# Single 256-column PSUM accumulation for the split-float32r matmuls, direct evacuation, and a re-laid constant pool

A Trainium2 kernel in Tile, reviewed for correctness before it was run.

## The reference

~~~python
import math
import jax, jax.numpy as jnp
from jax import lax
import numpy as np
D_MODEL = 2048
BATCH = 1
SEQ = 256
DEPTH = 2
N_MIXERS = 2
N_HEADS = 16
HEAD_DIM = D_MODEL // N_HEADS
DILATED_GROUPS = ((128, 1), (512, 4), (2048, 16))
N_GROUPS = len(DILATED_GROUPS)
D_FF = 5632
CONV_W = 3
NORM_EPS = 1e-5
ALIBI_MAX = 8.0
NEG_INF = -1e30
kernel_name = "hybrid_shortconv_dilated_alibi_encoder"
def alibi_slopes(n_heads):
    return jnp.asarray(2.0 ** (-ALIBI_MAX * np.arange(1, n_heads + 1) / n_heads), dtype=jnp.float32)
def rmsnorm(x, g):
    xf = x.astype(jnp.float32)
    y = xf * lax.rsqrt(jnp.mean(xf * xf, axis=-1, keepdims=True) + NORM_EPS)
    return (y * g.astype(jnp.float32)).astype(x.dtype)
def dwconv3(u, w, b):
    up = jnp.pad(u, ((0, 0), (1, 1), (0, 0)))
    return up[:, :-2] * w[0] + up[:, 1:-1] * w[1] + up[:, 2:] * w[2] + b
def short_conv_mixer(h, w_in, conv_w, conv_b, w_out):
    z = h @ w_in
    u, gate_b, gate_c = jnp.split(z, 3, axis=-1)
    y = gate_b * dwconv3(gate_c * u, conv_w, conv_b)
    return y @ w_out
def to_strided(x, d):
    B, S = x.shape[:2]
    rest = x.shape[2:]
    y = x.reshape((B, S // d, d) + rest)
    y = jnp.swapaxes(y, 1, 2)
    return y.reshape((B * d, S // d) + rest)
def from_strided(y, d, B):
    N, L = y.shape[:2]
    rest = y.shape[2:]
    z = y.reshape((B, d, L) + rest)
    z = jnp.swapaxes(z, 1, 2)
    return z.reshape((B, L * d) + rest)
def banded_attention(q, k, v, slopes, dil, half):
    N, L, H, Dh = q.shape
    blk = half
    nb = -(-L // blk)
    Lp = nb * blk
    qb = jnp.pad(q, ((0, 0), (0, Lp - L), (0, 0), (0, 0))).reshape(N, nb, blk, H, Dh)
    kp = jnp.pad(k, ((0, 0), (blk, Lp - L + blk), (0, 0), (0, 0))).reshape(N, nb + 2, blk, H, Dh)
    vp = jnp.pad(v, ((0, 0), (blk, Lp - L + blk), (0, 0), (0, 0))).reshape(N, nb + 2, blk, H, Dh)
    kw = jnp.concatenate([kp[:, :-2], kp[:, 1:-1], kp[:, 2:]], axis=2)
    vw = jnp.concatenate([vp[:, :-2], vp[:, 1:-1], vp[:, 2:]], axis=2)
    qi = jnp.arange(Lp).reshape(nb, blk)
    kj = jnp.arange(nb)[:, None] * blk + jnp.arange(3 * blk)[None, :] - blk
    delta = jnp.abs(kj[:, None, :] - qi[:, :, None])
    valid = (delta <= half) & ((kj >= 0) & (kj < L))[:, None, :]
    s = jnp.einsum('nbqhd,nbkhd->nbhqk', qb, kw).astype(jnp.float32) * (Dh ** -0.5)
    bias = -slopes[None, :, None, None] * (dil * delta).astype(jnp.float32)[:, None, :, :]
    s = jnp.where(valid[:, None, :, :][None], s + bias[None], NEG_INF)
    m = jnp.max(s, axis=-1, keepdims=True)
    p = jnp.exp(s - m)
    den = jnp.sum(p, axis=-1)
    o = jnp.einsum('nbhqk,nbkhd->nbqhd', p, vw.astype(jnp.float32))
    den_t = jnp.swapaxes(den, 2, 3)
    o = o / den_t[..., None]
    lse = jnp.swapaxes(m[..., 0], 2, 3) + jnp.log(den_t)
    return o.reshape(N, Lp, H, Dh)[:, :L], lse.reshape(N, Lp, H)[:, :L]
def dilated_attention_mixer(h, w_qkv, w_out):
    B, S, D = h.shape
    qkv = (h @ w_qkv).reshape(B, S, N_GROUPS, 3, N_HEADS, HEAD_DIM)
    slopes = alibi_slopes(N_HEADS)
    outs, lses = [], []
    for g, (window, dil) in enumerate(DILATED_GROUPS):
        half = (window // 2) // dil
        q = to_strided(qkv[:, :, g, 0], dil)
        k = to_strided(qkv[:, :, g, 1], dil)
        v = to_strided(qkv[:, :, g, 2], dil)
        o, lse = banded_attention(q, k, v, slopes, dil, half)
        outs.append(from_strided(o, dil, B))
        lses.append(from_strided(lse, dil, B))
    wts = jax.nn.softmax(jnp.stack(lses, axis=0), axis=0)
    o = jnp.sum(wts[..., None] * jnp.stack(outs, axis=0), axis=0)
    return o.reshape(B, S, D).astype(h.dtype) @ w_out
def conv_ffn(h, w_up, conv_w, conv_b, w_down):
    u = dwconv3(h @ w_up, conv_w, conv_b)
    a, b = jnp.split(u, 2, axis=-1)
    return (jax.nn.silu(a) * b) @ w_down
def setup_inputs(seed: int = 0) -> dict:
    key = jax.random.key(seed)
    ks = jax.random.split(key, 16)
    D, F = D_MODEL, D_FF
    n_a = (DEPTH + N_MIXERS - 1) // N_MIXERS
    n_b = DEPTH // N_MIXERS
    nrm = lambda k, shape, s: jax.random.normal(k, shape, jnp.float32) * s
    return {
        "x": nrm(ks[0], (BATCH, SEQ, D), 1.0),
        "mix_norm_g": 1.0 + nrm(ks[1], (DEPTH, D), 0.02),
        "ffn_norm_g": 1.0 + nrm(ks[2], (DEPTH, D), 0.02),
        "final_norm_g": 1.0 + nrm(ks[3], (D,), 0.02),
        "sc_w_in": nrm(ks[4], (n_a, D, 3 * D), D ** -0.5),
        "sc_conv_w": nrm(ks[5], (n_a, CONV_W, D), CONV_W ** -0.5),
        "sc_conv_b": nrm(ks[6], (n_a, D), 0.01),
        "sc_w_out": nrm(ks[7], (n_a, D, D), D ** -0.5),
        "attn_w_qkv": nrm(ks[8], (n_b, D, N_GROUPS * 3 * N_HEADS * HEAD_DIM), D ** -0.5),
        "attn_w_out": nrm(ks[9], (n_b, N_HEADS * HEAD_DIM, D), (N_HEADS * HEAD_DIM) ** -0.5),
        "ffn_w_up": nrm(ks[10], (DEPTH, D, 2 * F), D ** -0.5),
        "ffn_conv_w": nrm(ks[11], (DEPTH, CONV_W, 2 * F), CONV_W ** -0.5),
        "ffn_conv_b": nrm(ks[12], (DEPTH, 2 * F), 0.01),
        "ffn_w_down": nrm(ks[13], (DEPTH, F, D), F ** -0.5),
    }
def reference(x, mix_norm_g, ffn_norm_g, final_norm_g, sc_w_in, sc_conv_w, sc_conv_b, sc_w_out,
              attn_w_qkv, attn_w_out, ffn_w_up, ffn_conv_w, ffn_conv_b, ffn_w_down):
    for i in range(DEPTH):
        h = rmsnorm(x, mix_norm_g[i])
        j = i // N_MIXERS
        if i % N_MIXERS == 0:
            x = x + short_conv_mixer(h, sc_w_in[j], sc_conv_w[j], sc_conv_b[j], sc_w_out[j])
        else:
            x = x + dilated_attention_mixer(h, attn_w_qkv[j], attn_w_out[j])
        h = rmsnorm(x, ffn_norm_g[i])
        x = x + conv_ffn(h, ffn_w_up[i], ffn_conv_w[i], ffn_conv_b[i], ffn_w_down[i])
    return rmsnorm(x, final_norm_g)
_drawn_inputs = setup_inputs
def setup_inputs(seed=0):
    import zlib
    import numpy as np
    out = dict(_drawn_inputs(seed))
    spreads = {}
    factors = {'ffn_norm_g': 3.462, 'final_norm_g': 2.944, 'sc_conv_b': 6.7, 'ffn_conv_b': 7.172}
    for name, (base, spread) in spreads.items():
        noise = np.random.default_rng([zlib.crc32(name.encode()), seed]).standard_normal(out[name].shape)
        drawn = base * np.exp(spread * noise) if base else spread * noise
        out[name] = __import__('jax').numpy.asarray(drawn.astype(out[name].dtype))
    for name, factor in factors.items():
        out[name] = (out[name] * factor).astype(out[name].dtype)
    return out
~~~

## The kernel before

This version passed the check below.

~~~python
from collections import deque
from contextlib import ExitStack
import numpy as np
import concourse.bass as bass
import concourse.tile as tile
from concourse import mybir
from concourse._compat import with_exitstack
F32 = mybir.dt.float32
F32R = mybir.dt.float32r
AF = mybir.ActivationFunctionType
ALU = mybir.AluOpType
AX = mybir.AxisListType
P = 128
T = 256
D = 2048
KT = D // P
FF = 5632
NF = FF // P
CH = 11
NCH = NF // CH
H = 16
G = 3
EPS = 1e-5
ALIBI_MAX = 8.0
SLOPES = [float(v) for v in (2.0 ** (-ALIBI_MAX * np.arange(1, H + 1) / H)).astype(np.float32)]
RAW = 4
QSCALE = float(P) ** -0.5
@with_exitstack
def encoder_kernel(ctx: ExitStack, tc: tile.TileContext, xT, gs, scw, fcw, dist, w_first, w_in, w_so, w_v, w_qk, w_ao, w_up, w_dn, out):
    nc = tc.nc
    pe, dve, act = nc.tensor, nc.vector, nc.scalar
    cp = ctx.enter_context(tc.tile_pool(name="const", bufs=1))
    wp = ctx.enter_context(tc.tile_pool(name="weights", bufs=1))
    tp = ctx.enter_context(tc.tile_pool(name="temps", bufs=2))
    pp = ctx.enter_context(tc.tile_pool(name="psum", bufs=4, space=bass.MemoryType.PSUM))
    x = cp.tile([P, KT, T], F32, name="x")
    h = cp.tile([P, KT, 2 * T], F32R, name="h")
    g_sb = cp.tile([P, 5, KT], F32, name="g_sb")
    scw_sb = cp.tile([P, KT, 4], F32, name="scw_sb")
    fcw_sb = cp.tile([P, 2, 2 * NF, 4], F32, name="fcw_sb")
    ones = cp.tile([P, P], F32, name="ones")
    ident = cp.tile([P, P], F32, name="ident")
    acc = cp.tile([P, T], F32, name="acc")
    rr = cp.tile([P, T], F32, name="rr")
    eps = cp.tile([P, 2], F32, name="eps")
    rc = cp.tile([P, 2], F32, name="rc")
    dve.memset(ones, 1.0)
    dve.memset(eps, EPS)
    act.activation(rc, eps, AF.Sqrt)
    nc.sync.dma_start(g_sb, gs)
    nc.gpsimd.memset(ident, 0.0)
    nc.gpsimd.affine_select(
        out=ident, in_=ident, compare_op=ALU.not_equal, fill=1.0, base=0, pattern=[[-1, P]], channel_multiplier=1
    )
    def f32(ap):
        return ap.bitcast(F32)
    def split(hi, lo, src):
        ins = act.copy(hi, src)
        dve.tensor_sub(lo, src, f32(hi))
        return ins
    def load_w(src, n):
        raw = wp.tile([P, KT, P], F32, name="raw", tag="raw", bufs=RAW)
        nc.sync.dma_start(raw[:, :n, :], src)
        parts = []
        for k0 in range(0, n, 8):
            m = min(8, n - k0)
            w2 = wp.tile([P, 2, 8, P], F32R, name="w2", tag="w2", bufs=4)
            split(w2[:, 0, :m, :], w2[:, 1, :m, :], raw[:, k0 : k0 + m, :])
            parts += [(w2, k) for k in range(m)]
        return parts
    def mm1(ps, w, a, start, stop):
        pe.matmul(ps, w[:, 0, :], a, start=start, stop=False)
        return pe.matmul(ps[:, :T], w[:, 1, :], a[:, :T], start=False, stop=stop)
    def mm(ps, parts, a, ks):
        n = len(parts)
        ks = list(ks)
        while ks:
            w2 = parts[ks[0]][0]
            now = [k for k in ks if parts[k][0] is w2]
            ks = ks[len(now) :]
            for k in now:
                pe.matmul(ps, w2[:, 0, parts[k][1], :], a[:, k, :], start=k == 0, stop=False)
            for k in now:
                ins = pe.matmul(ps[:, :T], w2[:, 1, parts[k][1], :], a[:, k, :T], start=False, stop=k == n - 1)
        return ins
    def new_ps():
        return pp.tile([P, 2 * T], F32, name="ps", tag="ps", bufs=4)
    def gathered(ps, tag):
        tmp = tp.tile([P, T], F32, name="tmp", tag="tmp")
        act.copy(tmp, ps[:, T:])
        e = tp.tile([P, T], F32, name="e", tag=tag)
        dve.tensor_add(e, ps[:, :T], tmp)
        return e
    def scaled(ps, tag, r, e=None):
        g = gathered(ps, tag)
        if e is None:
            e = g
        dve.tensor_mul(e, g, r)
        return e
    def conv(c, e, w):
        act.activation(c, e, AF.Identity, bias=w[:, 3:4], scale=w[:, 1:2])
        dve.scalar_tensor_tensor(c[:, 1:], e[:, : T - 1], w[:, 0:1], c[:, 1:], op0=ALU.mult, op1=ALU.add)
        dve.scalar_tensor_tensor(c[:, : T - 1], e[:, 1:], w[:, 2:3], c[:, : T - 1], op0=ALU.mult, op1=ALU.add)
    def times_g(j, norm, halves):
        g = g_sb[:, norm, j : j + 1]
        hi, lo, s = h[:, j, :T], h[:, j, T:], x[:, j, :]
        if halves:
            hi, lo = (v.rearrange("p (i m) -> p i m", i=2) for v in (hi, lo))
            s = s.rearrange("p (m i) -> p i m", i=2)
        act.mul(hi, s, g)
        dve.scalar_tensor_tensor(lo, s, g, f32(hi), op0=ALU.mult, op1=ALU.subtract)
    def squares(j):
        if j == 0:
            act.square(acc, x[:, j, :])
        else:
            sq = tp.tile([P, T], F32, name="sq", tag="sq")
            act.square(sq, x[:, j, :])
            dve.tensor_add(acc, acc, sq)
    def ready(j, norm, halves):
        times_g(j, norm, halves)
        squares(j)
    def newton(r, v, t, whole=True):
        dve.tensor_mul(t, r, r)
        dve.tensor_mul(t, t, v)
        dve.tensor_scalar(t, t, -0.5, 1.5, op0=ALU.mult, op1=ALU.add)
        if whole:
            dve.tensor_mul(r, r, t)
    def rms():
        ps = pp.tile([P, 2 * T], F32, name="stat", tag="s", bufs=2)
        pe.matmul(ps[:, :T], ones, acc, start=True, stop=True)
        v = tp.tile([P, T], F32, name="v", tag="tmp")
        dve.tensor_scalar(v, ps[:, :T], 1.0 / D, EPS, op0=ALU.mult, op1=ALU.add)
        sd = tp.tile([P, T], F32, name="sd", tag="sq")
        act.activation(sd, v, AF.Sqrt)
        dve.reciprocal(rr, sd)
        newton(rr, v, tp.tile([P, T], F32, name="t", tag="sq"))
    def add_to_x(ps, j):
        e = gathered(ps, "e0")
        dve.tensor_add(x[:, j, :], x[:, j, :], e)
    def short_conv():
        with tc.tile_pool(name="sc", bufs=1) as sp:
            y = sp.tile([P, KT, 2 * T], F32R, name="y")
            def gate(j, es):
                u, c, b = es
                dve.tensor_mul(u, u, c)
                cv = sp.tile([P, T], F32, name="cv", tag="cv", bufs=2)
                conv(cv, u, scw_sb[:, j, :])
                dve.tensor_mul(b, b, cv)
                split(y[:, j, :T], y[:, j, T:], b)
            pss = [new_ps() for _ in range(3)]
            k0 = 0
            for n in (1, 1, 2, 2, 3, 3, 2, 1, 1):
                ks = slice(k0, k0 + n)
                nc.sync.dma_start(x[:, ks, :], xT[:, ks, :])
                raw = sp.tile([P, 3, 3 * P], F32, name="raw3", tag="raw3", bufs=3)
                nc.sync.dma_start(raw[:, :n, :], w_first[:, ks, :])
                for k in range(k0, k0 + n):
                    times_g(k, 0, False)
                w2 = sp.tile([P, 2, 3, 3 * P], F32R, name="w2s", tag="w2s", bufs=2)
                ins = split(w2[:, 0, :n, :], w2[:, 1, :n, :], raw[:, :n, :])
                for part in range(3):
                    for k in range(k0, k0 + n):
                        w = w2[:, :, k - k0, part * P : (part + 1) * P]
                        mm1(pss[part], w, h[:, k, :], k == 0, k == KT - 1)
                k0 += n
            nc.sync.dma_start(scw_sb, scw)
            for j in range(1, KT):
                es = []
                for part in range(3):
                    w = load_w(w_in[3 * j + part - 3], KT)
                    if j == 1 and part == 0:
                        first = [gathered(ps, f"e{part}") for part, ps in enumerate(pss)]
                        with tc.issue_after(ins.ins):
                            for k in range(KT):
                                squares(k)
                    ps = new_ps()
                    ins = mm(ps, w, h, range(KT))
                    if j == 1 and part == 1:
                        with tc.issue_after(ins.ins):
                            rms()
                        for e in first:
                            dve.tensor_mul(e, e, rr)
                        gate(0, first)
                        nc.sync.dma_start(fcw_sb, fcw)
                    if j == 1 and part == 0:
                        es.append(gathered(ps, "e0"))
                        continue
                    if j == 1 and part == 1:
                        dve.tensor_mul(es[0], es[0], rr)
                    es.append(scaled(ps, f"e{part}", rr))
                gate(j, es)
            for j in range(KT):
                w = load_w(w_so[j], KT)
                ps = new_ps()
                mm(ps, w, y, range(KT))
                add_to_x(ps, j)
                ready(j, 1, False)
    def last(ps, parts, a, j):
        xj = x[:, j, :]
        for k in range(CH):
            w2, i = parts[k]
            pe.matmul(ps[:, :T], w2[:, 0, i, :], a[:, k, T:], start=k == 0, stop=False)
            pe.matmul(ps[:, :T], w2[:, 1, i, :], a[:, k, :T], start=False, stop=False)
            pe.matmul(ps[:, :T], w2[:, 0, i, :], a[:, k, :T], start=False, stop=k == CH - 1)
        dve.tensor_add(xj, xj, ps[:, :T])
        if j < KT - 1:
            squares(j)
            act.mul(xj, xj, g_sb[:, 4, j : j + 1])
            return
        sq = tp.tile([P, T], F32, name="sq", tag="sq")
        act.square(sq, xj)
        st = pp.tile([P, 2 * T], F32, name="stat", tag="s", bufs=2)
        for n, src in enumerate((acc, sq)):
            for i in range(2):
                pe.matmul(
                    st[:, i : i + 1], src[:, i * P : (i + 1) * P], ones[:, 0:1], start=n == 0 and i == 0, stop=n == 1 and i == 1
                )
        dve.tensor_scalar_mul(xj, xj, g_sb[:, 4, j : j + 1])
        v = tp.tile([P, 2], F32, name="v", tag="m")
        dve.tensor_scalar(v, st[:, :2], 1.0 / D, EPS, op0=ALU.mult, op1=ALU.add)
        act.activation(rc, st[:, :2], AF.Sqrt, bias=eps[:, 0:1], scale=1.0 / D)
        dve.reciprocal(rc, rc)
        t = tp.tile([P, 2], F32, name="t", tag="den")
        newton(rc, v, t, False)
        dg = tp.tile([P, T], F32, name="dg", tag="e0")
        for i in range(2):
            dve.tensor_scalar(
                dg[:, i * P : (i + 1) * P], ident, rc[:, i : i + 1], t[:, i : i + 1], op0=ALU.mult, op1=ALU.mult
            )
        rb = pp.tile([P, 2 * T], F32, name="rb", tag="s", bufs=2)
        pe.matmul(rb[:, :T], ones, dg, start=True, stop=True)
        k0 = 0
        for n in (1, 2, 3, 4, 4, 2):
            ks = slice(k0, k0 + n)
            dve.tensor_mul(x[:, ks, :], x[:, ks, :], rb[:, :T].rearrange("p (a t) -> p a t", a=1).broadcast_to((P, n, T)))
            nc.sync.dma_start(out[:, ks, :], x[:, ks, :])
            k0 += n
    def ffn(l, nxt, halves):
        with tc.tile_pool(name=f"ff{l}", bufs=1) as sp:
            def up(c):
                a = sp.tile([P, CH, 2 * T], F32R, name="a", tag="a", bufs=2)
                for i in range(CH):
                    f = c * CH + i
                    cs = []
                    for part in range(2):
                        w = load_w(w_up[l, 2 * f + part], KT)
                        ps = new_ps()
                        mm(ps, w, h, range(KT))
                        if f == 0 and part == 0:
                            rms()
                        e = scaled(ps, f"e{part}", rr)
                        cv = sp.tile([P, T], F32, name="cv", tag=f"cv{part}", bufs=2)
                        conv(cv, e, fcw_sb[:, l, part * NF + f, :])
                        if part == 0:
                            act.activation(cv, cv, AF.Silu)
                        cs.append(cv)
                    dve.tensor_mul(cs[0], cs[0], cs[1])
                    split(a[:, i, :T], a[:, i, T:], cs[0])
                return a
            def down(c, a):
                for j in range(KT):
                    w = load_w(w_dn[l, c, j], CH)
                    ps = new_ps()
                    if c == NCH - 1 and nxt == 4:
                        last(ps, w, a, j)
                        continue
                    mm(ps, w, a, range(CH))
                    add_to_x(ps, j)
                    if c == NCH - 1:
                        ready(j, nxt, halves)
            a = up(0)
            for c in range(1, NCH):
                b = up(c)
                down(c - 1, a)
                a = b
            if nxt == 4:
                warm = tp.tile([P, 2], F32, name="warm", tag="den")
                act.activation(warm, f32(a[:, CH - 1, :2]), AF.Sqrt, bias=eps[:, 0:1], scale=0.0)
            down(NCH - 1, a)
    def attention():
        with tc.tile_pool(name="att", bufs=1) as sp:
            o = sp.tile([P, H, 2 * T], F32R, name="o")
            ds = sp.tile([P, 2, 2 * T], F32, name="ds")
            act.dma_start(ds, dist)
            rp = sp.tile([P, T], F32, name="rp")
            rq = sp.tile([P, T], F32, name="rq")
            vs = {}
            heads = {}
            tasks = deque()
            def norms():
                rms()
                dve.tensor_copy(rp.rearrange("p (i m) -> p i m", i=2), rr.rearrange("p (m i) -> p i m", i=2))
                dve.tensor_scalar_mul(rq, rp, QSCALE)
                for i in range(2):
                    ps = pp.tile([P, 2 * T], F32, name="stat", tag="s", bufs=2)
                    pe.transpose(ps[:, :P], rp[:, i * P : (i + 1) * P], ident)
                    dve.tensor_copy(rc[:, i : i + 1], ps[:, 0:1])
            def v_unit(hp, g):
                first = hp == 0 and g == 0
                if g == 0:
                    v = sp.tile([P, 2, 2, T], F32R, name="v", tag="v0", bufs=2)
                else:
                    v = sp.tile([P, 2, T], F32, name="v", tag=f"v{g}", bufs=2)
                ps = [new_ps(), new_ps()]
                for k0 in range(0, KT, 8):
                    raw = wp.tile([P, 8, T], F32, name="rawv", tag="raw", bufs=RAW)
                    nc.sync.dma_start(raw, w_v[3 * hp + g, :, k0 * T : (k0 + 8) * T])
                    for k1 in range(k0, k0 + 8, 4):
                        w2 = wp.tile([P, 4, 2, T], F32R, name="w2v", tag="w2", bufs=4)
                        split(w2[:, :, 0, :], w2[:, :, 1, :], raw[:, k1 - k0 : k1 - k0 + 4, :])
                        for k in range(k1, k1 + 4):
                            for i in range(2):
                                pe.matmul(ps[i], h[:, k, i * P : (i + 1) * P], w2[:, k - k1, :, :], start=k == 0, stop=False)
                        for k in range(k1, k1 + 4):
                            for i in range(2):
                                pe.matmul(
                                    ps[i][:, :T], h[:, k, T + i * P : T + (i + 1) * P], w2[:, k - k1, 0, :],
                                    start=False, stop=k == KT - 1,
                                )
                if first:
                    norms()
                for i in range(2):
                    tmp = tp.tile([P, T], F32, name="tmp", tag="tmp")
                    act.mul(tmp, ps[i][:, T:], rc[:, i : i + 1])
                    e = tp.tile([P, T], F32, name="e", tag="e0") if g == 0 else v[:, i, :]
                    dve.scalar_tensor_tensor(e, ps[i][:, :T], rc[:, i : i + 1], tmp, op0=ALU.mult, op1=ALU.add)
                    if g == 0:
                        split(v[:, i, 0, :], v[:, i, 1, :], e)
                vs[hp, g] = v
            def qk_unit(hd, g, part):
                w = load_w(w_qk[(hd * G + g) * 2 + part], KT)
                ps = new_ps()
                mm(ps, w, h, range(KT))
                r = rp if part else rq
                if g == 0:
                    e = scaled(ps, "e1", r)
                    t = sp.tile([P, 2 * T], F32R, name="qk", tag=f"qk{part}", bufs=2)
                    split(t[:, :T], t[:, T:], e)
                else:
                    t = sp.tile([P, T], F32, name="qkf", tag=f"qkf{part}", bufs=3)
                    scaled(ps, "e1", r, t)
                heads[hd, g, part] = t
            def mm3(out, l, lc, r, rc_, start, stop):
                lh, ll = l[:, lc], l[:, lc.start + T : lc.stop + T]
                rh, rl = r[:, rc_], r[:, rc_.start + T : rc_.stop + T]
                pe.matmul(out, lh, rh, start=start, stop=False)
                pe.matmul(out, lh, rl, start=False, stop=False)
                pe.matmul(out, ll, rh, start=False, stop=stop)
            def scores(hd, g):
                q, k = heads.pop((hd, g, 0)), heads.pop((hd, g, 1))
                if g == 0:
                    heads[hd] = [pp.tile([P, 2 * T], F32, name="s", tag="s", bufs=2) for _ in range(2)]
                for i in range(2):
                    s = heads[hd][i]
                    c = slice(i * P, (i + 1) * P)
                    if g == 0:
                        mm3(s[:, :T], q, c, k, slice(0, T), True, True)
                    else:
                        pe.matmul(s[:, T + (g - 1) * P : T + g * P], q[:, c], k[:, c], start=True, stop=True)
            def softmax(hd, i):
                s = heads[hd][i]
                b = sp.tile([P, 2 * T], F32, name="b", tag="b", bufs=2)
                dve.scalar_tensor_tensor(b, ds[:, i, :], -SLOPES[hd], s, op0=ALU.mult, op1=ALU.add)
                m = tp.tile([P, 1], F32, name="m", tag="m")
                dve.tensor_reduce(m, b, axis=AX.X, op=ALU.max, negate=True)
                den = tp.tile([P, 1], F32, name="den", tag="den")
                act.activation(b, b, AF.Exp, bias=m, accum_out=den)
                inv = tp.tile([P, 1], F32, name="inv", tag="inv")
                dve.reciprocal(inv, den)
                dve.tensor_scalar_mul(b, b, inv)
                heads[hd, "p", i] = b
            def transposes(hd, i):
                b = heads.pop((hd, "p", i))
                pt = pp.tile([P, 4, P], F32, name="pt", tag="pt", bufs=1)
                for n in range(4):
                    pe.transpose(pt[:, n, :], b[:, n * P : (n + 1) * P], ident)
                if i == 0:
                    heads[hd, "t"] = (
                        sp.tile([P, 2, 2, T], F32R, name="pT", tag="pT", bufs=1),
                        sp.tile([P, 2, T], F32, name="pF", tag="pF", bufs=1),
                    )
                t, tf = heads[hd, "t"]
                c = slice(i * P, (i + 1) * P)
                split(t[:, 0, :, c], t[:, 1, :, c], pt[:, 0:2, :])
                act.copy(tf[:, :, c], pt[:, 2:4, :])
            def pv(hd):
                t, tf = heads.pop((hd, "t"))
                c = slice((hd % 2) * P, (hd % 2 + 1) * P)
                ot = pp.tile([P, T], F32, name="ot", tag="ot", bufs=1)
                v = vs[hd // 2, 0]
                for j in range(2):
                    for vi, ti in ((0, 0), (0, 1), (1, 0)):
                        pe.matmul(ot, v[:, j, vi, c], t[:, ti, j, :], start=j == vi == ti == 0, stop=False)
                for g in (1, 2):
                    v = vs[hd // 2, g]
                    for i in range(2):
                        q = slice(i * P, (i + 1) * P)
                        pe.matmul(ot[:, q], v[:, i, c], tf[:, g - 1, q], start=False, stop=g == 2 and i == 1)
                hi, lo = (o[:, hd, z : z + T].rearrange("p (m i) -> p i m", i=2) for z in (0, T))
                src = ot.rearrange("p (i m) -> p i m", i=2)
                act.copy(hi, src)
                dve.tensor_sub(lo, src, f32(hi))
            def step(n=1):
                for _ in range(n):
                    if tasks:
                        tasks.popleft()()
            for hp in range(H // 2):
                for g in range(G):
                    v_unit(hp, g)
                    step()
                for hd in (2 * hp, 2 * hp + 1):
                    for g in range(G):
                        qk_unit(hd, g, 0)
                        step()
                        qk_unit(hd, g, 1)
                        step()
                        tasks.append(lambda hd=hd, g=g: scores(hd, g))
                    tasks.append(lambda hd=hd: (softmax(hd, 0), softmax(hd, 1)))
                    tasks.append(lambda hd=hd: transposes(hd, 0))
                    tasks.append(lambda hd=hd: transposes(hd, 1))
                    tasks.append(lambda hd=hd: pv(hd))
            first = []
            for j in range(2):
                w = load_w(w_ao[j], KT)
                ps = new_ps()
                mm(ps, w, o, range(KT - 1))
                step(3)
                first.append((ps, w))
            while tasks:
                step()
            for j in range(KT):
                if j < 2:
                    ps, w = first[j]
                    mm(ps, w, o, range(KT - 1, KT))
                else:
                    w = load_w(w_ao[j], KT)
                    ps = new_ps()
                    mm(ps, w, o, range(KT))
                add_to_x(ps, j)
                ready(j, 3, False)
    short_conv()
    ffn(0, 2, True)
    attention()
    ffn(1, 4, False)
def distances():
    big = np.float32(1e33)
    r = np.arange(P)
    out = np.full((P, 2, 2 * T), big, np.float32)
    for i in range(2):
        tq = (2 * r + i)[:, None]
        tk = np.concatenate([2 * r, 2 * r + 1])[None, :]
        d = np.abs(tq - tk)
        out[:, i, :T] = np.where(d <= 64, d, big)
        tk = (2 * r + i)[None, :]
        d = np.abs(tq - tk)
        for n, (dil, half) in enumerate(((4, 64), (16, 64))):
            out[:, i, T + n * P : T + (n + 1) * P] = np.where((d % dil == 0) & (d // dil <= half), d, big)
    return out
def kernel(x, mix_norm_g, ffn_norm_g, final_norm_g, sc_w_in, sc_conv_w, sc_conv_b, sc_w_out,
           attn_w_qkv, attn_w_out, ffn_w_up, ffn_conv_w, ffn_conv_b, ffn_w_down):
    import concourse.bacc as bacc
    from concourse.bass_utils import run_bass_kernel_spmd
    def arr(a):
        return np.asarray(a)
    def con(a):
        return np.ascontiguousarray(a)
    def tiles(w):
        w = arr(w)
        *b, k, n = w.shape
        w = w.reshape(*b, k // P, P, n // P, P)
        nb = len(b)
        w = w.transpose(*range(nb), nb + 2, nb + 1, nb, nb + 3)
        return w.reshape(*b, n // P, P, k // P * P)
    def vec(v):
        v = arr(v)
        v = v.reshape(*v.shape[:-1], v.shape[-1] // P, P)
        return np.moveaxis(v, -1, 0)
    xT = con(arr(x)[0].T.reshape(KT, P, T).transpose(1, 0, 2))
    gs = con(np.stack(
        [vec(arr(mix_norm_g)[0]), vec(arr(ffn_norm_g)[0]), vec(arr(mix_norm_g)[1]), vec(arr(ffn_norm_g)[1]), vec(final_norm_g)],
        axis=1))
    scw = con(np.concatenate([vec(arr(sc_conv_w)[0]), vec(sc_conv_b)], axis=1).transpose(0, 2, 1))
    fcw = con(np.concatenate([vec(ffn_conv_w), vec(ffn_conv_b)[:, :, None, :]], axis=2).transpose(0, 1, 3, 2))
    w_in = tiles(arr(sc_w_in)[0]).reshape(3, KT, P, KT * P)
    w_in = con(w_in[[0, 2, 1]].transpose(1, 0, 2, 3)).reshape(3 * KT, P, KT * P)
    w_first = con(w_in[:3].reshape(3, P, KT, P).transpose(1, 2, 0, 3)).reshape(P, KT, 3 * P)
    w_so = con(tiles(arr(sc_w_out)[0]))
    qkv = arr(attn_w_qkv)[0].reshape(KT, P, G, 3, H, P)
    w_qk = con(qkv[:, :, :, :2].transpose(4, 2, 3, 1, 0, 5)).reshape(H * G * 2, P, KT * P)
    w_v = con(qkv[:, :, :, 2].reshape(KT, P, G, H // 2, 2 * P).transpose(3, 2, 1, 0, 4)).reshape(H // 2 * G, P, KT * 2 * P)
    w_ao = con(tiles(arr(attn_w_out)[0]))
    w_up = tiles(ffn_w_up).reshape(2, 2, NF, P, KT * P)
    w_up = con(w_up.transpose(0, 2, 1, 3, 4)).reshape(2, 2 * NF, P, KT * P)
    w_dn = arr(ffn_w_down).reshape(2, NCH, CH, P, KT, P)
    w_dn = con(w_dn.transpose(0, 1, 4, 3, 2, 5)).reshape(2, NCH, KT, P, CH * P)
    named = dict(xT=xT, gs=gs, scw=scw, fcw=fcw, dist=distances(), w_first=w_first, w_in=w_in[3:], w_so=w_so, w_v=w_v, w_qk=w_qk,
                 w_ao=w_ao, w_up=w_up, w_dn=w_dn)
    nc = bacc.Bacc("TRN2", target_bir_lowering=False, num_devices=1)
    arrays, args = {}, {}
    for name, a in named.items():
        arrays[f"in_{name}"] = a
        args[name] = nc.dram_tensor(f"in_{name}", a.shape, mybir.dt.from_np(a.dtype), kind="ExternalInput").ap()
    args["out"] = nc.dram_tensor("out_y", (P, KT, T), F32, kind="ExternalOutput").ap()
    with tile.TileContext(nc) as tc:
        encoder_kernel(tc, **args)
    r = run_bass_kernel_spmd(nc, [arrays], core_ids=[0])
    y = np.asarray(r.results[0]["out_y"])
    return con(y.transpose(1, 0, 2).reshape(D, T).T)[None]
~~~

## The change

Each weight and activation is split into a float32r high and low part, and the product is hi·hi + hi·lo + lo·hi. The earlier version kept hi·lo in the right half of a PSUM tile and joined the halves with a ScalarE copy and a VectorE add. This version accumulates all three products into one 256-column region, so each result is read from PSUM by a single instruction: a multiply by the norm factor, an add into `x`, or a plain or scaled copy. The constant pool is reordered and a few small pads are added to shift SBUF addresses.

~~~diff
--- before.py
+++ after.py
@@ -23,8 +23,9 @@
 EPS = 1e-5
 ALIBI_MAX = 8.0
 SLOPES = [float(v) for v in (2.0 ** (-ALIBI_MAX * np.arange(1, H + 1) / H)).astype(np.float32)]
 RAW = 4
+TPAD = 16
 QSCALE = float(P) ** -0.5
 @with_exitstack
 def encoder_kernel(ctx: ExitStack, tc: tile.TileContext, xT, gs, scw, fcw, dist, w_first, w_in, w_so, w_v, w_qk, w_ao, w_up, w_dn, out):
     nc = tc.nc
@@ -32,22 +33,22 @@
     cp = ctx.enter_context(tc.tile_pool(name="const", bufs=1))
     wp = ctx.enter_context(tc.tile_pool(name="weights", bufs=1))
     tp = ctx.enter_context(tc.tile_pool(name="temps", bufs=2))
     pp = ctx.enter_context(tc.tile_pool(name="psum", bufs=4, space=bass.MemoryType.PSUM))
+    g_sb = cp.tile([P, 5, KT], F32, name="g_sb")
+    eps = cp.tile([P, 2], F32, name="eps")
+    rc = cp.tile([P, 24], F32, name="rc")
     x = cp.tile([P, KT, T], F32, name="x")
     h = cp.tile([P, KT, 2 * T], F32R, name="h")
-    g_sb = cp.tile([P, 5, KT], F32, name="g_sb")
     scw_sb = cp.tile([P, KT, 4], F32, name="scw_sb")
     fcw_sb = cp.tile([P, 2, 2 * NF, 4], F32, name="fcw_sb")
     ones = cp.tile([P, P], F32, name="ones")
     ident = cp.tile([P, P], F32, name="ident")
     acc = cp.tile([P, T], F32, name="acc")
-    rr = cp.tile([P, T], F32, name="rr")
-    eps = cp.tile([P, 2], F32, name="eps")
-    rc = cp.tile([P, 2], F32, name="rc")
+    rr = cp.tile([P, T + 48], F32, name="rr")[:, :T]
     dve.memset(ones, 1.0)
     dve.memset(eps, EPS)
-    act.activation(rc, eps, AF.Sqrt)
+    act.activation(rc[:, :2], eps, AF.Sqrt)
     nc.sync.dma_start(g_sb, gs)
     nc.gpsimd.memset(ident, 0.0)
     nc.gpsimd.affine_select(
         out=ident, in_=ident, compare_op=ALU.not_equal, fill=1.0, base=0, pattern=[[-1, P]], channel_multiplier=1
@@ -68,35 +69,32 @@
             split(w2[:, 0, :m, :], w2[:, 1, :m, :], raw[:, k0 : k0 + m, :])
             parts += [(w2, k) for k in range(m)]
         return parts
     def mm1(ps, w, a, start, stop):
-        pe.matmul(ps, w[:, 0, :], a, start=start, stop=False)
-        return pe.matmul(ps[:, :T], w[:, 1, :], a[:, :T], start=False, stop=stop)
+        pe.matmul(ps, w[:, 0, :], a[:, :T], start=start, stop=False)
+        pe.matmul(ps, w[:, 0, :], a[:, T:], start=False, stop=False)
+        return pe.matmul(ps, w[:, 1, :], a[:, :T], start=False, stop=stop)
     def mm(ps, parts, a, ks):
         n = len(parts)
         ks = list(ks)
         while ks:
             w2 = parts[ks[0]][0]
             now = [k for k in ks if parts[k][0] is w2]
             ks = ks[len(now) :]
             for k in now:
-                pe.matmul(ps, w2[:, 0, parts[k][1], :], a[:, k, :], start=k == 0, stop=False)
+                pe.matmul(ps, w2[:, 0, parts[k][1], :], a[:, k, :T], start=k == 0, stop=False)
             for k in now:
-                ins = pe.matmul(ps[:, :T], w2[:, 1, parts[k][1], :], a[:, k, :T], start=False, stop=k == n - 1)
+                pe.matmul(ps, w2[:, 0, parts[k][1], :], a[:, k, T:], start=False, stop=False)
+            for k in now:
+                ins = pe.matmul(ps, w2[:, 1, parts[k][1], :], a[:, k, :T], start=False, stop=k == n - 1)
         return ins
+    tp.tile([P, TPAD], F32, name="padt", tag="padt", bufs=1)
     def new_ps():
-        return pp.tile([P, 2 * T], F32, name="ps", tag="ps", bufs=4)
-    def gathered(ps, tag):
-        tmp = tp.tile([P, T], F32, name="tmp", tag="tmp")
-        act.copy(tmp, ps[:, T:])
-        e = tp.tile([P, T], F32, name="e", tag=tag)
-        dve.tensor_add(e, ps[:, :T], tmp)
-        return e
+        return pp.tile([P, 2 * T], F32, name="ps", tag="ps", bufs=4)[:, :T]
     def scaled(ps, tag, r, e=None):
-        g = gathered(ps, tag)
         if e is None:
-            e = g
-        dve.tensor_mul(e, g, r)
+            e = tp.tile([P, T], F32, name="e", tag=tag)
+        dve.tensor_mul(e, ps, r)
         return e
     def conv(c, e, w):
         act.activation(c, e, AF.Identity, bias=w[:, 3:4], scale=w[:, 1:2])
         dve.scalar_tensor_tensor(c[:, 1:], e[:, : T - 1], w[:, 0:1], c[:, 1:], op0=ALU.mult, op1=ALU.add)
@@ -134,10 +132,9 @@
         act.activation(sd, v, AF.Sqrt)
         dve.reciprocal(rr, sd)
         newton(rr, v, tp.tile([P, T], F32, name="t", tag="sq"))
     def add_to_x(ps, j):
-        e = gathered(ps, "e0")
-        dve.tensor_add(x[:, j, :], x[:, j, :], e)
+        dve.tensor_add(x[:, j, :], x[:, j, :], ps)
     def short_conv():
         with tc.tile_pool(name="sc", bufs=1) as sp:
             y = sp.tile([P, KT, 2 * T], F32R, name="y")
             def gate(j, es):
@@ -168,9 +165,13 @@
                 es = []
                 for part in range(3):
                     w = load_w(w_in[3 * j + part - 3], KT)
                     if j == 1 and part == 0:
-                        first = [gathered(ps, f"e{part}") for part, ps in enumerate(pss)]
+                        first = []
+                        for i in range(3):
+                            e = tp.tile([P, T], F32, name="e", tag=f"e{i}")
+                            act.copy(e, pss[i])
+                            first.append(e)
                         with tc.issue_after(ins.ins):
                             for k in range(KT):
                                 squares(k)
                     ps = new_ps()
@@ -182,9 +183,11 @@
                             dve.tensor_mul(e, e, rr)
                         gate(0, first)
                         nc.sync.dma_start(fcw_sb, fcw)
                     if j == 1 and part == 0:
-                        es.append(gathered(ps, "e0"))
+                        e = tp.tile([P, T], F32, name="e", tag="e0")
+                        act.copy(e, ps)
+                        es.append(e)
                         continue
                     if j == 1 and part == 1:
                         dve.tensor_mul(es[0], es[0], rr)
                     es.append(scaled(ps, f"e{part}", rr))
@@ -196,14 +199,10 @@
                 add_to_x(ps, j)
                 ready(j, 1, False)
     def last(ps, parts, a, j):
         xj = x[:, j, :]
-        for k in range(CH):
-            w2, i = parts[k]
-            pe.matmul(ps[:, :T], w2[:, 0, i, :], a[:, k, T:], start=k == 0, stop=False)
-            pe.matmul(ps[:, :T], w2[:, 1, i, :], a[:, k, :T], start=False, stop=False)
-            pe.matmul(ps[:, :T], w2[:, 0, i, :], a[:, k, :T], start=False, stop=k == CH - 1)
-        dve.tensor_add(xj, xj, ps[:, :T])
+        mm(ps, parts, a, range(CH))
+        dve.tensor_add(xj, xj, ps)
         if j < KT - 1:
             squares(j)
             act.mul(xj, xj, g_sb[:, 4, j : j + 1])
             return
@@ -217,12 +216,12 @@
                 )
         dve.tensor_scalar_mul(xj, xj, g_sb[:, 4, j : j + 1])
         v = tp.tile([P, 2], F32, name="v", tag="m")
         dve.tensor_scalar(v, st[:, :2], 1.0 / D, EPS, op0=ALU.mult, op1=ALU.add)
-        act.activation(rc, st[:, :2], AF.Sqrt, bias=eps[:, 0:1], scale=1.0 / D)
-        dve.reciprocal(rc, rc)
+        act.activation(rc[:, :2], st[:, :2], AF.Sqrt, bias=eps[:, 0:1], scale=1.0 / D)
+        dve.reciprocal(rc[:, :2], rc[:, :2])
         t = tp.tile([P, 2], F32, name="t", tag="den")
-        newton(rc, v, t, False)
+        newton(rc[:, :2], v, t, False)
         dg = tp.tile([P, T], F32, name="dg", tag="e0")
         for i in range(2):
             dve.tensor_scalar(
                 dg[:, i * P : (i + 1) * P], ident, rc[:, i : i + 1], t[:, i : i + 1], op0=ALU.mult, op1=ALU.mult
@@ -307,24 +306,25 @@
                     nc.sync.dma_start(raw, w_v[3 * hp + g, :, k0 * T : (k0 + 8) * T])
                     for k1 in range(k0, k0 + 8, 4):
                         w2 = wp.tile([P, 4, 2, T], F32R, name="w2v", tag="w2", bufs=4)
                         split(w2[:, :, 0, :], w2[:, :, 1, :], raw[:, k1 - k0 : k1 - k0 + 4, :])
-                        for k in range(k1, k1 + 4):
-                            for i in range(2):
-                                pe.matmul(ps[i], h[:, k, i * P : (i + 1) * P], w2[:, k - k1, :, :], start=k == 0, stop=False)
+                        for z in range(2):
+                            for k in range(k1, k1 + 4):
+                                for i in range(2):
+                                    pe.matmul(
+                                        ps[i], h[:, k, i * P : (i + 1) * P], w2[:, k - k1, z, :], start=k == z == 0, stop=False
+                                    )
                         for k in range(k1, k1 + 4):
                             for i in range(2):
                                 pe.matmul(
-                                    ps[i][:, :T], h[:, k, T + i * P : T + (i + 1) * P], w2[:, k - k1, 0, :],
+                                    ps[i], h[:, k, T + i * P : T + (i + 1) * P], w2[:, k - k1, 0, :],
                                     start=False, stop=k == KT - 1,
                                 )
                 if first:
                     norms()
                 for i in range(2):
-                    tmp = tp.tile([P, T], F32, name="tmp", tag="tmp")
-                    act.mul(tmp, ps[i][:, T:], rc[:, i : i + 1])
                     e = tp.tile([P, T], F32, name="e", tag="e0") if g == 0 else v[:, i, :]
-                    dve.scalar_tensor_tensor(e, ps[i][:, :T], rc[:, i : i + 1], tmp, op0=ALU.mult, op1=ALU.add)
+                    act.mul(e, ps[i], rc[:, i : i + 1])
                     if g == 0:
                         split(v[:, i, 0, :], v[:, i, 1, :], e)
                 vs[hp, g] = v
             def qk_unit(hd, g, part):
~~~

## The check

The check is the build for the chip, then a run in the instruction-level simulator with its race detector on. The run must end, and the outputs must be finite and agree with the reference within bounds. The ways it can end:

A. it passes
B. a data race: two accesses to the same memory (SBUF, PSUM or DRAM) that nothing orders, a PSUM bank conflict among them
C. a semaphore race: a wait that different increments can meet, or an increment or clear that is not ordered with a wait and can change what the wait sees
D. deadlock or hang: instructions wait on each other for ever, whether the build finds the cycle, the simulator stops, or the run times out
E. NaN or inf turns up in an output or on the way
F. wrong values: finite, but they differ from the reference by more than the check allows
G. a read of memory that was never written or still holds another tile's data, or an access out of bounds
H. the build refuses the kernel: no space, an operand or instruction that the hardware rules do not allow, or a check of the builder such as low-precision accumulation
I. the chip stops the program with an error

## The review, before the run

**Accumulation groups.** In `mm`, the only start is `start=k == 0` in the first loop of the first chunk. The only stop is `stop=k == n - 1` in the last loop of the last chunk. With n=16 the chunks are 8+8, and with n=11 they are 8+3, so the stop is always the final matmul.

The split call in the output projection (`range(KT - 1)`, then `range(KT - 1, KT)`) opens at k=0 and closes at k=15. Its second call issues no start. `mm1` starts on the first of its three matmuls and stops on the third.

In `v_unit`, `start=k == z == 0` chains to k==z and z==0. It is true only for k=0, z=0, once per `i`. At k=1, z=1 it is false. These groups, all in `ps` tiles, live in separate 2 KiB tiles, so none of their starts clears another open group's written bits.

**Right half of the bank.** `new_ps` still allocates `[P, 2 * T]` but returns `[:, :T]`. Columns 256..511 are now never written, so any remaining reader would read memory that was never written.

Every user was searched. `scaled`, `add_to_x`, `last`, the two `act.copy` sites in `short_conv` and `act.mul(e, ps[i], ...)` all take the sliced view. No caller of `gathered` remains. The tiles in `rms`, `norms`, `scores` and `pv` are allocated separately.

**PSUM space.** Tags are ps 4, s 2, pt 1 and ot 1, which makes eight banks, as before.

**Slots.** In the first convolution group, three `pss` tiles are held and part 0 of j=1 takes the fourth. The `act.copy(e, pss[i])` reads come before part 1 needs a slot.

Tag `e0` holds `first[0]` and `es[0]` together, which is two tiles against two buffers. `first` is consumed by `gate(0, first)` before j=2 allocates again. At the end of attention, two held weights use four `w2` tiles against bufs=4, and j=0 finishes before j=2 loads. Every reuse waits only on earlier code, so no cycle over slots can form.

**Ordering.** `issue_after(ins.ins)` still receives the last ScalarE split for `squares`, and the last matmul of `mm` for `rms`. `mm` still returns that instruction. Both edges point backwards in program order. In `ffn`, `scaled` now holds its PSUM tile until `rr` is ready, but `rms` needs only an `s` tile and three other `ps` slots exist. Tile tracks the remaining reads and writes.

**Engine rules.** `dve.tensor_mul(e, ps, r)` and `dve.tensor_add(x[:, j, :], x[:, j, :], ps)` have one PSUM input each. The Trainium skill's PSUM page allows a VectorE instruction one tensor input from PSUM. `act.mul` uses a `[P, 1]` scale pointer, as the old code did.

**Views.** `rr` is now a slice of a `[P, T + 48]` tile. `rr.rearrange("p (m i) -> p i m", i=2)` splits a unit-stride 256-element run, so the wider row does not matter. `rc` is `[P, 24]`. Whole-tile uses became `rc[:, :2]`, including the call to `newton`, and the others index `i : i + 1`. The pads are never read.

**SBUF space.** Attention is the peak. Constants were 55,680 bytes per partition, weights 65,536, temps about 10,432 and the attention pool 79,872, about 211,520 in all. The change adds 192 (`rr`), 64 (`rc`) and 64 (`padt`), giving about 211,840. The Trainium skill's SBUF page puts usable space near 208 KiB, or 212,992, so about 1.1 KiB remains.

**Numerics.** The same three products are summed in fp32, and only the order changes. `last` already used one accumulator. For V, (hi·hi + lo·hi + hi·lo)·rc replaces the same sum scaled in two pieces.

**Least trusted place.** `tp.tile([P, TPAD], F32, name="padt", ...)` is never written or read. A builder that objected to an unused tile, or a tighter SBUF limit than computed, would refuse the kernel. Since a slot is given at first write, this tile should only enlarge the pool.

Chances: A 0.91, B 0.01, C 0.005, D 0.015, E 0.005, F 0.015, G 0.01, H 0.025, I 0.005.

Forecast: A

## The result

The version passed the check.

## An earlier try

An earlier version of this change read memory that it had not written, or went out of bounds:

~~~text
RuntimeError: Attempt to read data for sbuf tensor rr_78 (id: 16) accessed memory that's uninitialized
~~~

From that version to this one:

~~~diff
--- before.py
+++ after.py
@@ -36,8 +36,7 @@
     pp = ctx.enter_context(tc.tile_pool(name="psum", bufs=4, space=bass.MemoryType.PSUM))
     g_sb = cp.tile([P, 5, KT], F32, name="g_sb")
     eps = cp.tile([P, 2], F32, name="eps")
-    rc = cp.tile([P, 2], F32, name="rc")
-    cp.tile([P, 16], F32, name="pad0")
+    rc = cp.tile([P, 24], F32, name="rc")
     x = cp.tile([P, KT, T], F32, name="x")
     h = cp.tile([P, KT, 2 * T], F32R, name="h")
     scw_sb = cp.tile([P, KT, 4], F32, name="scw_sb")
@@ -45,11 +44,10 @@
     ones = cp.tile([P, P], F32, name="ones")
     ident = cp.tile([P, P], F32, name="ident")
     acc = cp.tile([P, T], F32, name="acc")
-    rr = cp.tile([P, T], F32, name="rr")
-    cp.tile([P, 48], F32, name="pad1")
+    rr = cp.tile([P, T + 48], F32, name="rr")[:, :T]
     dve.memset(ones, 1.0)
     dve.memset(eps, EPS)
-    act.activation(rc, eps, AF.Sqrt)
+    act.activation(rc[:, :2], eps, AF.Sqrt)
     nc.sync.dma_start(g_sb, gs)
     nc.gpsimd.memset(ident, 0.0)
     nc.gpsimd.affine_select(
@@ -91,7 +89,7 @@
         return ins
     tp.tile([P, TPAD], F32, name="padt", tag="padt", bufs=1)
     def new_ps():
-        return pp.tile([P, T], F32, name="ps", tag="ps", bufs=4)
+        return pp.tile([P, 2 * T], F32, name="ps", tag="ps", bufs=4)[:, :T]
     def scaled(ps, tag, r, e=None):
         if e is None:
             e = tp.tile([P, T], F32, name="e", tag=tag)
@@ -169,9 +167,9 @@
                     w = load_w(w_in[3 * j + part - 3], KT)
                     if j == 1 and part == 0:
                         first = []
-                        for part, ps in enumerate(pss):
-                            e = tp.tile([P, T], F32, name="e", tag=f"e{part}")
-                            act.copy(e, ps)
+                        for i in range(3):
+                            e = tp.tile([P, T], F32, name="e", tag=f"e{i}")
+                            act.copy(e, pss[i])
                             first.append(e)
                         with tc.issue_after(ins.ins):
                             for k in range(KT):
@@ -219,10 +217,10 @@
         dve.tensor_scalar_mul(xj, xj, g_sb[:, 4, j : j + 1])
         v = tp.tile([P, 2], F32, name="v", tag="m")
         dve.tensor_scalar(v, st[:, :2], 1.0 / D, EPS, op0=ALU.mult, op1=ALU.add)
-        act.activation(rc, st[:, :2], AF.Sqrt, bias=eps[:, 0:1], scale=1.0 / D)
-        dve.reciprocal(rc, rc)
+        act.activation(rc[:, :2], st[:, :2], AF.Sqrt, bias=eps[:, 0:1], scale=1.0 / D)
+        dve.reciprocal(rc[:, :2], rc[:, :2])
         t = tp.tile([P, 2], F32, name="t", tag="den")
-        newton(rc, v, t, False)
+        newton(rc[:, :2], v, t, False)
         dg = tp.tile([P, T], F32, name="dg", tag="e0")
         for i in range(2):
             dve.tensor_scalar(
~~~

## Which parts matter

Each of these was run through the same check:

- the change without its part at lines 44 to 73 (from `rr = cp.tile([P, T], F32, name="rr")`) of the kernel before: was refused by the build ("AssertionError: matmul output free dimension mismatch: expected 512 (rhs free dimension), but got 256 /   line 506, in kernel: encoder_kernel(tc, **args) /   line 442, in encoder_kernel: short_conv()")
- the change without its part at lines 82 to 139 (from `pe.matmul(ps, w2[:, 0, parts[k][1], :], a[:, k, :], start=k == 0, stop`) of the kernel before: was refused by the build ("AssertionError: matmul output free dimension mismatch: expected 256 (rhs free dimension), but got 512 /   line 510, in kernel: encoder_kernel(tc, **args) /   line 446, in encoder_kernel: short_conv()")
- the change without its part at lines 200 to 224 (from `for k in range(CH):`) of the kernel before: was refused by the build ("AssertionError: activation free size mismatch: AP[0] has 24 elements per partition, AP[1] has 2 elements per partition /   line 448, in encoder_kernel: ffn(1, 4, False) /   line 282, in ffn: down(NCH - 1, a)")

## Why

**Loop variable around the first evacuation.** This is where the earlier try broke, and the code explains its message. The kernel before used a list comprehension, `first = [gathered(ps, f"e{part}") for part, ps in enumerate(pss)]`. The names inside a comprehension do not escape it.

The earlier try wrote a plain statement, `for part, ps in enumerate(pss):`, inside `for part in range(3):`. On the trip j=1, part 0, the inner loop leaves `part` at 2. `ps` is also overwritten, but `ps = new_ps()` follows and replaces it.

With `part` at 2, the three remaining tests for j=1 with part 0 or part 1 are all false. The trip falls through to `es.append(scaled(ps, f"e{part}", rr))`. No write to `rr` comes before it: the first `rms()` call in the code is on the next trip, after the matmuls of part 1. The tool named exactly that tensor: "Attempt to read data for sbuf tensor rr_78 (id: 16) accessed memory that's uninitialized".

The passing version uses `for i in range(3):` with `pss[i]`. The enclosing loop does not read `i`, and `part` stays 0. The trip then takes the `act.copy(e, ps)` branch and reaches `continue` without touching `rr`. `dve.tensor_mul(es[0], es[0], rr)` applies the factor one trip later, after `rms()`.

That diff also replaced the unused tiles `pad0` and `pad1` and widened the PSUM tile. No run separates those edits, but none of them moves the first read of `rr`.

**One accumulator per result.** Columns 256 to 511 of a `ps` tile are no longer written, so producers and consumers had to change together. Two runs with a part left out show the producers' side of this. Keeping the old `mm1`, with the old `rr`, `eps` and `rc` lines, was refused with "expected 512 (rhs free dimension), but got 256". Keeping the old `mm`, `new_ps`, `gathered`, `scaled` and `add_to_x` was refused with "expected 256 (rhs free dimension), but got 512". The shape check caught both partial edits before any value was computed.

**Starts and stops.** In `mm`, only the first of the three loops carries `start=k == 0`, and only the last carries `stop=k == n - 1`. In `v_unit`, `start=k == z == 0` is true once per `i`. Had it stayed `k == 0`, the pass with z=1 would on a chip have cleared the bank's written bits. On a chip it would then have overwritten the sum of the high-part products for k=0 to 3, already in the bank by then, giving a finite wrong sum. That slip is not run.

**The wider `rc`.** Every use of the whole tile had to become `rc[:, :2]`. Leaving the old text in `last` was refused: "AP[0] has 24 elements per partition, AP[1] has 2 elements per partition". Columns 0 and 1 of `rc` are filled early by `act.activation(rc[:, :2], eps, AF.Sqrt)`, so a read of them placed too early would have given finite wrong values, not an uninitialised read. In `v_unit`, `norms()` comes before `act.mul(e, ps[i], rc[:, i : i + 1])` in code order, so the new write precedes the read.

**Evacuation operands.** `dve.tensor_mul(e, ps, r)` and `dve.tensor_add(x[:, j, :], x[:, j, :], ps)` each take one PSUM input, which VectorE can read correctly.

**Not settled.** All three left-out runs ended in a build refusal, so none of them tests values or ordering. The `short_conv` and `v_unit` parts have no such run. Nothing shows what `padt` or the reordered constants do.

## On a chip

The pass says nothing about whether the shorter evacuation or the shifted SBUF addresses change the time on a chip, or whether the float32r products of the high and low parts round there as in the simulator; nothing shown covers either. The Trainium skill's PSUM page says written bits persist from earlier kernels; in the code each changed accumulation into a `ps` tile opens with a start, so by that page stale bits should not matter here.

## The review in hindsight

The forecast was right. One step that supports it is the search for readers of the unwritten half: "Every user was searched." It listed each consumer of the sliced view, and the starts and stops were counted correctly for n=16 and n=11 and for `v_unit`. The SBUF sum was worked out with numbers and agrees with the pass.

There is one real gap. The review examined "the two `act.copy` sites in `short_conv`" for slots and columns, but did not check the control flow around them. A comprehension had become a loop statement inside `for part in range(3):`, with three later tests on `part`. The name `i` is what keeps `part` at 0 and the first use of `rr` after `rms()`. The review never closed this, and the earlier try failed at this very place. It put its least trust in `padt`, which proved harmless.

## What to carry to other kernels

When a list comprehension becomes a loop statement inside another loop, check that its variables do not overwrite names the outer body tests later. A changed name can send one trip down a different branch and read a tile before its first write, as happened with `rr`. When an accumulator or a tile changes width, list every producer and consumer: the builder refused each half-converted version tried here, but a buffer already filled with a placeholder gives no such warning if it is read too early.
